# A change to a kernel

A Trainium2 kernel in raw Bass. Each change is traced through the code before it is run; then its result is given, and at the end why.

## The inputs

From the reference program:

~~~python
D_MODEL = 1024
BATCH = 1
SEQ = 256
DEPTH = 2
CHUNK = 64
HG_HEADS = 4
HG_DK = 128
HG_W = HG_HEADS * HG_DK
RET_HEADS = 4
RET_DK = 128
RET_DV = 256
RET_QK = RET_HEADS * RET_DK
RET_V = RET_HEADS * RET_DV
ML_HEADS = 4
ML_DK = 128
ML_DV = 256
ML_QK = ML_HEADS * ML_DK
ML_V = ML_HEADS * ML_DV
CONV_W = 4
D_FF = 4 * D_MODEL
EPS = 1e-6
GATE_CAP = 15.0
ROPE_BASE = 10000.0
N_EVEN = (DEPTH + 1) // 2
N_ODD = DEPTH // 2
EVEN_IN = 4 * HG_W + 2 * RET_QK + 2 * RET_V
EVEN_OUT = HG_W + RET_V
ODD_IN = 2 * ML_QK + 2 * ML_V + 2 * ML_HEADS
DEPTH_2 = 1
N_HEADS_ATTN = 8
HEAD_DIM = 64
ATTN_WIDTH = N_HEADS_ATTN * HEAD_DIM
MOBA_BLOCK = 256
MOBA_TOPK = 3
Q_CHUNK = 32
ROPE_THETA = 500000.0
ROT_DIM = HEAD_DIM // 4
CONV_WIDTH = 512
CONV_K = 3
N_BRANCH = 2
IN_COLS = 3 * ATTN_WIDTH + 3 * CONV_WIDTH + N_BRANCH * D_MODEL
N_GROUPS = 4
EXPERTS_PER_GROUP = 8
N_EXPERTS = N_GROUPS * EXPERTS_PER_GROUP
TOPK_IN_GROUP = 2
D_EXPERT = 512
MOE_BLOCK = 128
N_MOD = 6
def setup_inputs(seed=0):
    out = dict(first_inputs(seed))
    for name, value in second_inputs(seed + 1).items():
        if name != "x":
            out[name + "_2"] = value
    return out
def setup_inputs(seed=0):
    import zlib
    import numpy as np
    out = dict(_drawn_inputs(seed))
    spreads = {}
    factors = {'hg_lower_bound': 2.865,
     'od_conv_b': 6.742,
     'b_ada_2': 5.265,
     'g_norm1_2': 8.0,
     'g_norm2_2': 35.877,
     'g_q_2': 64.0,
     'g_k_2': 64.0,
     'conv_b_2': 64.0,
     'b_rg_2': 64.0,
     'b_re_2': 64.0,
     'w_pa_2': 3.709}
    for name, (base, spread) in spreads.items():
        noise = np.random.default_rng([zlib.crc32(name.encode()), seed]).standard_normal(out[name].shape)
        drawn = base * np.exp(spread * noise) if base else spread * noise
        out[name] = __import__('jax').numpy.asarray(drawn.astype(out[name].dtype))
    for name, factor in factors.items():
        out[name] = (out[name] * factor).astype(out[name].dtype)
    return out
~~~

## The kernel

This version passes the check below. Parts that the changes do not touch are left out, as marked.

~~~python
from contextlib import ExitStack
import numpy as np
import concourse.bass as bass
from concourse import mybir
F32 = mybir.dt.float32
ALU = mybir.AluOpType
ACT = mybir.ActivationFunctionType
AX = mybir.AxisListType
P = 128
T = 256
TT = T // P
D = 1024
# ... lines 13 to 15 left out
NB = 512
# ... lines 17 to 21 left out
NE, NG, EG, DE = 32, 4, 8, 512
GCAP = 15.0
SLOTS = 3
WSLOTS = 4
BW = 4096
# ... lines 27 to 44 left out
C_ID = 0
# ... lines 46 to 56 left out
M_DEC = M_LEV + 8 * P
M_CS = M_DEC + 4 * 3 * P
M_END = M_CS + 4 * 64
R_G = 0
# ... lines 61 to 65 left out
R_C = 104
R_END = 112
# ... lines 68 to 76 left out
AR_END = 14592
CAP = 32
GRP = 4
# ... lines 80 to 93 left out
def shape_constants():
# ... lines 95 to 109 left out
    for tt in range(TT):
# ... lines 111 to 122 left out
    for h in range(4):
        lg = np.log1p(-np.exp2(-5.0 - h))
        at = M_DEC + h * 3 * P
        diag = np.where(s <= t, np.exp(lg * (t - s)), 0.0)
        mix[:, at:at + P] = diag
        mix[:, at + P:at + 2 * P] = np.exp(lg * (t + P - s))
        mix[:, at + 2 * P:at + 3 * P] = diag
    inv = (10000.0 ** (-np.arange(64, dtype=np.float32) / np.float32(64))).astype(np.float32)
    ang = (pos[:, None] * inv[None, :]).astype(np.float32)
    for tt in range(TT):
# ... lines 133 to 135 left out
def block_program(nc, A, out):
    ctx = ExitStack()
    with ctx:
        sems = {}
        def sem(name):
            if name not in sems:
                sems[name] = ctx.enter_context(nc.semaphore(name))
            return sems[name]
        def sb(name, *shape):
            return ctx.enter_context(nc.sbuf_tensor(name, list(shape), F32))
        def sb_i(name, *shape):
            return ctx.enter_context(nc.sbuf_tensor(name, list(shape), mybir.dt.int32))
        X = sb("x_rows", P, TT, D)
        XH = sb("normalised", P, TT * D + KT * T)
        XN = XH[:, 0:TT * D].rearrange("p (t n) -> p t n", t=TT)
        HT = XH[:, TT * D:TT * D + KT * T].rearrange("p (k t) -> p k t", k=KT)
        PR = sb("proj_rows", P, TT, 10 * NB)
        W = sb("weights", P, WSLOTS, BW)
        AR = sb("arena", P, AR_END)
        GA = sb("ga_rows", P, 2, D)
        CK = sb("constants", P, C_KEEP)
        GC = sb("g_cols", P, R_END)
        BC = sb("b_ada_cols", P, 48)
        MC = sb("mod_cols", P, 4, KT)
        GM = sb("gain_cols", P, 2, KT)
        ST = sb("stats", P, 256)
        HN = sb("head_gains", P, 128 + 256 + 256 + 128)
        RB = sb("router_bias", P, NG + NE)
        WR = sb("router_weights", P, KT, NG + NE)
        WG = sb("gate_weights", P, KT, 8)
        G4 = sb("gate_bias", 4, 4)
        PS = ctx.enter_context(nc.psum_tensor("PS", [P, 8, NB], F32))
        GB = PR[:, 0, 0:D]
        def ar(at, *shape):
            n = int(np.prod(shape))
            v = AR[:, at:at + n]
            if len(shape) == 1:
                return v
            names = "abcd"[:len(shape)]
            return v.rearrange(f"p ({' '.join(names)}) -> p {' '.join(names)}",
                               **{c: k for c, k in zip(names[:-1], shape[:-1])})
        K1 = 1024
        QT, KTT, BT = ar(0, 4, T), ar(K1, 4, T), ar(2 * K1, 4, T)
        EX = [ar((3 + i) * K1, K1) for i in range(2)]
        QS = [ar((5 + i) * K1, 4, T) for i in range(2)]
# ... lines 181 to 186 stand in the diff
        BO = ar(10 * K1, 512)
        LF = ar(5 * K1, 2, 512)
        RR = XN[:, :, :]
        RT = ar(0, 8, T)
        PT = ar(2 * K1, 4, 3 * P)
        HB = ar(4 * K1, 2 * K1)
        YT = ar(8 * K1, 12, T)
        CR = ar(11 * K1, 8 * (T + 3))
        CRv = CR.rearrange("p (a b) -> p a b", a=8)
        CT = ar(0, 8, T)
        HBW = ar(6 * K1, 4, 3 * P)
        GR = AR[0:4, 4 * K1:6 * K1].rearrange("p (a b) -> p a b", a=8)
        T2 = ar(0, 8, T)
        AS = ar(2 * K1, AH, 3 * P)
        APT = ar(5 * K1, 24, P)
        UT = ar(8 * K1, 4 * (T + 2))
        UTv = UT.rearrange("p (a b) -> p a b", a=4)
        BGT = ar(9 * K1 + 16, 4, T)
        YBT = ar(10 * K1 + 16, 4, T)
        YAT = ar(11 * K1 + 16, 4, T)
# ... lines 207 to 221 left out
        def row_sums(b):
            at = (GA[:, :, :].rearrange("p a b -> p (a b)"), PR[:, 1, 3072:5120],
                  XH[:, 0:TT * D])[(b >= B_OD_IN) + (b >= B_IN2)]
            return [at[:, i * 512:(i + 1) * 512].rearrange("p (k t) -> p k t", k=4) for i in range(4)]
# ... lines 226 to 254 left out
        CS = ST[:, 104:112]
        IDN = CK[:, C_ID:C_ID + P]
        ONE = CK[:, C_ONE:C_ONE + P]
        def colb(ap, n):
            return ap.unsqueeze(2).to_broadcast([P, ap.shape[1], n])
        def midb(ap, n):
            return ap.unsqueeze(1).to_broadcast([P, n, ap.shape[1]])
        def moe_slot(j):
# ... lines 263 to 269 left out
            at = AR_END - (WSLOTS + 4 - s) * BW
            return AR[:, at:at + BW]
# ... lines 272 to 277 left out
            return 16 * (b // SLOTS + 1)
        def n_type(w, at):
            return w[:, bass.ds(at, NB)].rearrange("(k p) n -> p k n", p=P)
        def k_type(w, at):
            return w[bass.ds(at, NB), :].rearrange("(k p) n -> p k n", p=P)
        def wn(s):
            return W[:, s, :].rearrange("p (k n) -> p k n", k=KT)
        def wk(s):
            return W[:, s, :].rearrange("p (k n) -> p k n", k=4)
        ROW_LOADS = [(R_G + 8 * (2 * l + i), 0, A["norm_g"][l, 2 * i].rearrange("(k p) -> k p", p=P))
                     for l in range(2) for i in range(2)]
        ROW_LOADS += [
            (R_CW, 0, A["od_conv_w"][0].rearrange("j (k p) -> (j k) p", p=P)),
            (R_CB, 0, A["od_conv_b"].rearrange("a (k p) -> (a k) p", p=P)),
            (R_G1, 0, A["g_norm1_2"].rearrange("a (k p) -> (a k) p", p=P)),
            (R_G2, 0, A["g_norm2_2"].rearrange("a (k p) -> (a k) p", p=P)),
            (R_CW2, 0, A["conv_w_2"][0].rearrange("j (k p) -> (j k) p", p=P)),
            (R_CB2, 0, A["conv_b_2"].rearrange("a (k p) -> (a k) p", p=P)),
            (R_C, 0, A["c_2"].rearrange("a (k p) -> (a k) p", p=P)),
            (0, P, A["b_ada_2"].rearrange("a (k p) -> (a k) p", p=P)),
# ... lines 298 to 304 stand in the diff
            ld("head_in", HN[:, 384:640], A["od_ml_norm_g"][0].partition_broadcast(P))
            ld("head_in", HN[:, 640:704], A["g_q_2"][0].partition_broadcast(P))
            ld("head_in", HN[:, 704:768], A["g_k_2"][0].partition_broadcast(P))
            ld("router_in", RB[:, 0:NG], A["b_rg_2"][0].partition_broadcast(P))
            ld("router_in", RB[:, NG:NG + NE], A["b_re_2"][0].partition_broadcast(P))
            ld("router_in", WR[:, :, 0:NG], A["w_rg_2"][0].rearrange("(k p) n -> p k n", p=P))
            ld("router_in", WR[:, :, NG:NG + NE], A["w_re_2"][0].rearrange("(k p) n -> p k n", p=P))
            ld("gate_in", WG[:, :, :], A["od_w_in"][0, :, 6 * NB:6 * NB + 8].rearrange("(k p) n -> p k n", p=P))
            for g in range(2):
                ld("gate_in", G4[:, g:g + 1], A["od_gate_b"][0, g].rearrange("(h a) -> h a", a=1))
        block = ctx.enter_context(nc.Block())
        @block.sync
        def _(sp):
            def load(b, src):
                s = slot_of(b)
                if b >= SLOTS:
                    sp.wait_ge(sem("block_used"), b - SLOTS + 1)
                sp.dma_start(W[:, s, :].rearrange("p (k n) -> p k n", n=src.shape[2]), src)\
# ... lines 323 to 328 stand in the diff
                sp.dma_start(dst, src).then_inc(sem(name), 16)
            w1f = A["w1_2"][0].rearrange("e d f -> (e d) f")
            w3f = A["w3_2"][0].rearrange("e d f -> (e d) f")
            w2f = A["w2_2"][0].rearrange("e d f -> (e d) f")
            def expert_load(j):
                q, kind, x = j // QB, j % QB // GRP, j % GRP
                e = q * GRP + x
                src = (w1f[e * D:(e + 1) * D], w3f[e * D:(e + 1) * D], w2f[e * DE:(e + 1) * DE])[kind]
                sp.dma_start(moe_slot(j), src.rearrange("(p k) n -> p (k n)", p=P))\
                  .then_inc(sem(f"slot{moe_block_slot(j)}_full"), 16)
# ... lines 339 to 347 stand in the diff
                    small_loads(ld)
            for b in range(EV_OUT):
                load(B_EV_OUT + b, k_type(A["ev_w_out"][0], b * NB))
            def mlp_loads(l, base):
                w1, w2 = A["mlp_w1"][l], A["mlp_w2"][l]
                for b in range(MLP_B):
                    if b < NGRP:
                        load(base + b, n_type(w1, b * NB))
                    else:
                        load(base + b, k_type(w2, (b - NGRP) * NB))
                    if l == 0 and b == 2:
                        ld("ga_in", GA[:, 0, :], A["b_ada_2"][0, 2 * D:3 * D].partition_broadcast(P))
                        ld("ga_in", GA[:, 1, :], A["b_ada_2"][0, 5 * D:6 * D].partition_broadcast(P))
                    if 3 <= b < 3 + ADA:
                        j = ADA * l + b - 3
                        sp.wait_ge(sem("ada_free"), j + 1)
                        sp.dma_start(AW, n_type(A["w_ada_2"][0], j * NB)).then_inc(sem("ada_full"), 16)
            mlp_loads(0, B_MLP0)
            for b in range(OD_IN):
                load(B_OD_IN + b, n_type(A["od_w_in"][0], b * NB))
# ... lines 368 to 378 left out
            def slot_free(j, before):
                sp.wait_ge(sem("block_used"), before + (B_MOE + (j - NSLOT) // GRP * GRP + GRP))
            def last_load(x, half):
                e, at = NE - GRP + x, slice(half * NB, (half + 1) * NB)
                src = w2f[e * DE:(e + 1) * DE].rearrange("(p k) n -> p k n", p=P)
                dst = moe_slot(MOE_BLOCKS - GRP + x).rearrange("p (k n) -> p k n", k=4)
                sp.dma_start(dst[:, :, at], src[:, :, at]).then_inc(sem(f"last{half}_full"), 16)
# ... lines 386 to 395 left out
            sp.wait_ge(sem("block_used"), B_PB + 1)
            expert_load(0)
            expert_load(1)
            sp.wait_ge(sem("block_used"), B_IN2_AT[9] + 1)
            expert_load(2)
            expert_load(3)
            sp.wait_ge(sem("mg_T"), 4)
            expert_load(4)
            expert_load(5)
            for c in range(2):
                sp.wait_ge(sem("block_used"), B_WO + c + 1)
                expert_load(6 + c)
            sp.wait_ge(sem("h2_raw"), 4)
            expert_load(8)
            round_loads(NSLOT, 0)
            n_rounds = rounds(sp)
            with sp.If(n_rounds > 1):
                with sp.Fori(1, n_rounds) as r:
                    sp.wait_ge(sem("block_used"), r * MOE_BLOCKS + B_MOE)
                    round_loads(0, r * MOE_BLOCKS)
            out_v = out[0].rearrange("(t p) n -> p t n", p=P)
            for half in range(2):
                at = slice(half * NB, (half + 1) * NB)
                for tt in range(TT):
                    sp.wait_ge(sem(f"x_final{tt}"), half + 1)
                    sp.dma_start(out_v[:, tt, at], X[:, tt, at]).then_inc(sem("out_stored"), 16)
            sp.wait_ge(sem("out_stored"), 64)
        @block.gpsimd
        def _(pool):
# ... lines 425 to 433 left out
            def norm_powers(n):
                for tt in range(TT):
                    power(tt, tt + 1, D, "x_sq", 2 * n + tt + 1)
# ... lines 437 to 493 left out
        def _(pe):
            mm = nc.tensor.matmul
            def quad(bank, srcs):
                for j, s in enumerate(srcs):
                    last = nc.tensor.transpose(PS[:, bank, j * P:(j + 1) * P], s, IDN)
                return last
            def transpose_stream(n):
                for q in range(4):
# ... lines 502 to 504 left out
                    quad(4 + q, [XN[:, tt, (4 * half + j) * P:(4 * half + j + 1) * P] for j in range(4)])\
                        .then_inc(sem("xT_ready"), 1)
            def open_rows(tt):
                for half in range(2):
                    mm(PS[:, 2 * tt + half, :], IDN, X[:, tt, half * NB:(half + 1) * NB],
                       start=True, stop=False, skip_group_check=True)
            proj_n = [0]
            def proj_block(b, norm=None):
# ... lines 513 to 516 left out
                for tt in range(TT):
                    if norm is not None:
                        pe.wait_ge(sem("hT_ready"), 4 * norm + 2 * tt + 2)
                    for k in range(KT):
                        last = mm(PS[:, 2 * (n % 2) + tt, :], HT[:, k, tt * P:(tt + 1) * P], wn(s)[:, k, :],
# ... lines 522 to 524 left out
            def seven_block(b):
# ... lines 526 to 532 left out
                def product(at, lhs, rhs, first):
                    for k in range(4):
                        last = mm(at, lhs[:, k, :], rhs[:, k, :], start=(first and k == 0), stop=(k == 3),
# ... lines 536 to 553 left out
                proj_n[0] += 1
            def modulation(l):
                pe.wait_ge(sem("ada_sum"), ADA * (l + 1))
                pe.wait_ge(sem("y_rows"), 2 * l + 1)
                for j in range(4):
                    for n in range(4):
                        mm(PS[:, 7, 4 * j + n:4 * j + n + 1], AC[:, j, n * P:(n + 1) * P], ONE[:, 0:1],
                           start=True, stop=True)
                for j in range(2):
                    last = mm(PS[:, j, :], ONE, AC[:, 4 + j, :], start=True, stop=True)
                last.then_inc(sem("mod_raw"), 1)
            def out_block(b, lhs, k0, first, last_k, bank=0, mark=True):
                s = slot_of(b)
                pe.wait_ge(sem(f"slot{s}_full"), fulls(b))
                for tt in range(TT):
                    for kk in range(4):
                        for n in range(2):
                            last = mm(PS[:, bank + 2 * tt + n, :], lhs[:, k0 + kk, tt * P:(tt + 1) * P],
                                      wk(s)[:, kk, n * NB:(n + 1) * NB],
                                      start=(first and kk == 0), stop=(last_k and kk == 3))
# ... lines 574 to 585 stand in the diff
            pe.wait_ge(sem("proj_taken"), 1)
            for tt in range(TT):
                last = quad(4 + tt, [PR[:, tt, h * P:(h + 1) * P] for h in range(4)])
            last.then_inc(sem("hg_qT_raw"), 1)
            seven_block(B_EV_IN + 2)
            pe.wait_ge(sem("hg_f"), 1)
# ... lines 592 to 597 stand in the diff
            pe.wait_ge(sem("hg_kT"), 2)
            for tt in range(TT):
                for h in range(4):
                    last = mm(PS[:, 6 + tt, h * P:(h + 1) * P], LF[:, tt, h * P:(h + 1) * P],
                              CK[:, C_TRI:C_TRI + P], start=True, stop=True)
            last.then_inc(sem("hg_b_raw"), 1)
            def level(n):
                if n == 0:
                    pe.wait_ge(sem("hg_qT"), 2)
                    q, k = QT, KTT
                else:
                    pe.wait_ge(sem("hg_qs"), n)
                    pe.wait_ge(sem("hg_ks"), n)
                    q, k = QS[(n - 1) % 2], KS[(n - 1) % 2]
                if n >= 2:
                    pe.wait_ge(sem("hg_masked"), n - 1)
                bank = 4 + 2 * (n % 2)
                if n == 8:
                    for h in range(4):
                        last = mm(PS[:, bank, h * P:(h + 1) * P], k[:, h, 0:P], q[:, h, P:T],
                                  start=True, stop=True)
                else:
                    for tt in range(TT):
                        for h in range(4):
# ... lines 622 to 627 stand in the diff
                if b == 4:
                    pe.wait_ge(sem("hg_bT"), 2)
                for n in levels:
                    level(n)
            seven_block(B_EV_IN + 8)
            pe.wait_ge(sem("hg_masked"), 8)
            pe.wait_ge(sem("hg_s01"), 1)
            for tt in range(TT):
                for h in range(4):
                    o = PS[:, 6 + tt, h * P:(h + 1) * P]
                    last = mm(o, SC[:, 4 * tt + h, :], PR[:, tt, 2 * NB + h * P:2 * NB + (h + 1) * P],
                              start=True, stop=(tt == 0))
                    if tt:
                        last = mm(o, S01[:, h, :], PR[:, 0, 2 * NB + h * P:2 * NB + (h + 1) * P],
                                  start=False, stop=True)
            last.then_inc(sem("mix_out"), 1)
            pe.wait_ge(sem("rope_done"), 1)
            for tt in range(TT):
                if tt:
                    pe.wait_ge(sem("ret_T"), 2)
# ... lines 648 to 651 left out
            def mixed_T(quads, ready, values_):
                for (bank, tt, col, _), value in zip(quads, values_):
                    pe.wait_ge(sem(ready), value)
                    quad(bank, [PR[:, tt, col + j * P:col + (j + 1) * P] for j in range(4)])\
                        .then_inc(sem("mix_T_raw"), 1)
            def scores(lhs, waits):
                for h in range(4):
                    pe.wait_ge(sem(waits[h][0]), waits[h][1])
                    mm(PS[:, 4 + h, 0:T], lhs[:, 4 + h, 0:P], lhs[:, h, 0:T], start=True, stop=True)
                    mm(PS[:, 4 + h, T:T + P], lhs[:, 4 + h, P:T], lhs[:, h, P:T], start=True, stop=True)\
                        .then_inc(sem("score_raw"), 1)
            def values(col, n, dens=None):
                pe.wait_ge(sem("score_p"), 4 * n)
                for tt in range(TT):
                    for h in range(4):
                        v = slice(col + h * RV_D, col + (h + 1) * RV_D)
                        o = PS[:, 4 + 2 * tt + h // 2, (h % 2) * RV_D:(h % 2 + 1) * RV_D]
                        parts = [(PT[:, h, 0:P], 0)] if tt == 0 else [(PT[:, h, P:2 * P], 0), (PT[:, h, 2 * P:3 * P], 1)]
                        for i, (left, st) in enumerate(parts):
                            last = mm(o, left, PR[:, st, v], start=(i == 0), stop=(i == len(parts) - 1))
                        if dens is not None:
                            for i, (left, st) in enumerate(parts):
                                last = mm(dens[:, 4 * tt + h:4 * tt + h + 1], left, ONE[:, 0:1],
# ... lines 675 to 685 left out
            def mlp(l, base, norm):
                transpose_stream(norm)
                pe.wait_ge(sem("hT_ready"), 4 * norm + 4)
                for g in range(NGRP):
# ... lines 690 to 694 left out
                    for j in range(4):
                        for k in range(KT):
                            last = mm(PS[:, 4 + 2 * h + j // 2, (j % 2) * T:(j % 2 + 1) * T],
# ... lines 698 to 702 left out
                def product(bank, g, lhs, k0, rows, rhs):
                    for i in range(2):
                        last = mm(PS[:, bank, :], lhs[:, k0 + i, rows], rhs[:, i, :],
# ... lines 706 to 732 left out
            for g in range(2):
                for k in range(KT):
                    last = mm(PS[0:4, 7, g * T:(g + 1) * T], WG[:, k, 4 * g:4 * g + 4], HT[:, k, :],
# ... lines 736 to 747 left out
            for j, row in enumerate((3, 6)):
                for tt in range(TT):
                    last = mm(PS[:, 4, 8 * j + 4 * tt:8 * j + 4 * tt + 4], GR[:, row, tt * P:(tt + 1) * P],
                              IDN[0:4, 0:4], start=True, stop=True)
            last.then_inc(sem("acol_raw"), 1)
            for h in range(4):
                last = mm(PS[:, 5 + h // 2, (h % 2) * T:(h % 2 + 1) * T], CK[0:4, C_SEL + h * P:C_SEL + (h + 1) * P],
# ... lines 755 to 780 left out
            def logits(h):
# ... lines 782 to 785 left out
                mm(PS[:, bank, 0:P], T2[pr, h // 2, 0:P], T2[pr, 4 + h // 2, 0:P], start=True, stop=True)
                mm(PS[:, bank, P:3 * P], T2[pr, h // 2, P:T], T2[pr, 4 + h // 2, 0:T], start=True, stop=True)\
# ... lines 788 to 800 left out
            for tt in range(TT):
                for h in range(AH):
                    o = PS[:, 6 + tt, h * AD:(h + 1) * AD]
                    v = slice(1024 + h * AD, 1024 + (h + 1) * AD)
                    for st in range(tt + 1):
                        last = mm(o, APT[:, 3 * h + tt + st, :], PR[:, st, v], start=(st == 0), stop=(st == tt))
# ... lines 807 to 836 left out
            pe.wait_ge(sem("x_new"), 9)
# ... lines 838 to 840 left out
            for tt in range(TT):
                for k in range(KT):
                    if k % 4 == 0:
                        pe.wait_ge(sem("hT_ready"), 20 + 2 * tt + k // 4 + 1)
                    last = mm(PS[:, 4, tt * 64:tt * 64 + NG + NE], HT[:, k, tt * P:(tt + 1) * P], WR[:, k, :],
                              start=(k == 0), stop=(k == KT - 1))
            last.then_inc(sem("router_raw"), 1)
            pe.wait_ge(sem("x_new"), 10)
# ... lines 849 to 855 left out
            mm(PS[:, 4, 0:NE], CK[:, C_CAU:C_CAU + P], SEL[:, 0, :], start=True, stop=True)
            mm(PS[:, 4, NE:2 * NE], ONE, SEL[:, 0, :], start=True, stop=False)
            mm(PS[:, 4, NE:2 * NE], CK[:, C_CAU:C_CAU + P], SEL[:, 1, :], start=False, stop=True)
            mm(PS[:, 4, 64:64 + NE], ONE, SEL[:, 0, :], start=True, stop=False)
            mm(PS[:, 4, 64:64 + NE], ONE, SEL[:, 1, :], start=False, stop=True).then_inc(sem("places_raw"), 1)
            pe.wait_ge(sem("h2_rows"), 4)
            n_rounds = rounds(pe)
            def gather():
                for dt in range(KT):
                    for tt in range(TT):
                        last = mm(PS[:, 6 + dt // 4, (dt % 4) * P:(dt % 4 + 1) * P], H2R[:, tt, dt * P:(dt + 1) * P],
# ... lines 867 to 869 left out
            def scatter(half, last_quad=False):
                for tt in range(TT):
                    last = mm(PS[:, 2 * tt + half, :], SWT[:, tt * P:(tt + 1) * P], YSB[:, half * NB:(half + 1) * NB],
# ... lines 873 to 875 left out
            def quad_of_experts(q, r):
# ... lines 877 to 886 left out
                for kind in range(2):
# ... lines 888 to 890 left out
                    for k in range(KT):
                        for x in range(GRP):
                            w = moe_slot(q * QB + kind * GRP + x).rearrange("p (k n) -> p k n", k=KT)
                            last = mm(PS[CAP * x:CAP * (x + 1), 4 + kind, :], XG[:, k, CAP * x:CAP * (x + 1)],
# ... lines 895 to 902 left out
                for j in range(4):
                    last = nc.tensor.transpose(PS[:, 4, j * P:(j + 1) * P], HIDR[:, j * P:(j + 1) * P], IDN)
                last.then_inc(sem("ex_T"), 1)
                pe.wait_ge(sem("ex_weights"), n + 1)
                for tt in range(TT):
                    last = nc.tensor.transpose(PS[:, 5, tt * P:(tt + 1) * P],
                                               SELW[:, tt, :, :].rearrange("p e c -> p (e c)"), IDN)
# ... lines 910 to 916 left out
                for half in range(2):
# ... lines 918 to 921 left out
                    for kk in range(4):
                        for x in range(GRP):
                            w = moe_slot(q * QB + 2 * GRP + x).rearrange("p (k n) -> p k n", k=4)
                            last = mm(PS[CAP * x:CAP * (x + 1), 6 + half, :], HIDT[:, kk, CAP * x:CAP * (x + 1)],
# ... lines 926 to 940 left out
        def _(act):
            a = nc.scalar.activation
            chain = [0]
            def link(ins):
                chain[0] += 1
                ins.then_inc(sem("act_step"), 1)
                act.wait_ge(sem("act_step"), chain[0])
            n_proj = [0]
            def evac(cols, func, scale=1.0):
                n = n_proj[0]
                act.wait_ge(sem("block_used"), PROJ_BLOCKS[n] + 1)
                src = PS[:, 2 * (n % 2):2 * (n % 2) + 2, :]
                a(PR[:, :, cols:cols + NB], src, func, scale=scale).then_inc(sem("proj_taken"), 1)
                n_proj[0] += 1
                act.wait_ge(sem("proj_taken"), n + 1)
            def part(b, i):
                m, n = SEVEN.index(b), PROJ_BLOCKS.index(b)
                bank = 2 * (n % 2)
                at = (0, 512, T, 768)[i]
                src = PS[:, bank + 1, T:NB] if i == 1 else PS[:, bank, 0:T]
                act.wait_ge(sem("proj_part"), 5 * m + i + 1)
                a(part_rows(b)[:, at:at + T], src, ACT.Copy).then_inc(sem("part_read"), 1)
            def parts(b):
                for i in range(4):
                    part(b, i)
            def finish(b, cols, func=ACT.Copy, scale=1.0):
                m, n = SEVEN.index(b), PROJ_BLOCKS.index(b)
                act.wait_ge(sem("part_sum"), m + 1)
                act.wait_ge(sem("block_used"), b + 1)
                last = a(PR[:, 1, cols:cols + T], PS[:, 2 * (n % 2), 0:T], func, scale=scale)
                if func != ACT.Copy or scale != 1.0:
                    top, low = PR[:, 0, cols:cols + NB], PR[:, 1, cols + T:cols + NB]
                    a(top, top, func, scale=scale)
                    last = a(low, low, func, scale=scale)
                last.then_inc(sem("proj_taken"), 1)
                n_proj[0] += 1
# ... lines 977 to 993 stand in the diff
            parts(B_EV_IN + 1)
            finish(B_EV_IN + 1, NB, ACT.Sigmoid)
            part(B_EV_IN + 2, 0)
            part(B_EV_IN + 2, 1)
            act.wait_ge(sem("hg_qT_raw"), 1)
            for tt in range(TT):
                a(QT[:, :, tt * P:(tt + 1) * P], PS[:, 4 + tt, :].rearrange("p (h t) -> p h t", h=4), ACT.Copy)\
                    .then_inc(sem("hg_qT"), 1)
            part(B_EV_IN + 2, 2)
            act.wait_ge(sem("hg_f"), 1)
            a(LF, PR[:, :, NB:2 * NB], ACT.Ln).then_inc(sem("hg_lf"), 1)
            part(B_EV_IN + 2, 3)
            part(B_EV_IN + 3, 0)
# ... lines 1007 to 1018 stand in the diff
                a(EX[(n - 1) % 2], EX[(n - 1) % 2], ACT.Exp).then_inc(sem("hg_exp"), 1)
            def even_evac(b):
                evac(b * NB, *kinds[b])
            for levels, b in (((1, 2, 3, 4), 4), ((5, 6), 5), ((7, 8), 6), ((), 7)):
                for n in levels:
                    level_exp(n)
                even_evac(b)
            act.wait_ge(sem("hg_prod"), 9)
            a(S01, PS[:, 4, :].rearrange("p (h t) -> p h t", h=4), ACT.Copy).then_inc(sem("hg_s01"), 1)
            parts(B_EV_IN + 8)
            finish(B_EV_IN + 8, 8 * NB, ACT.Silu)
            def squares(src, dst, wait, v, name):
                act.wait_ge(sem(wait), v)
                a(dst, src, ACT.Square).then_inc(sem(name), 1)
            squares(PS[:, 6:8, :], HB[:, 0:1024].rearrange("p (a b) -> p a b", a=2), "mix_out", 1, "mix_sq")
            for q in range(4):
                tt, half = q // 2, q % 2
                act.wait_ge(sem("ret_T_raw"), q + 1)
                a(RT[:, 4 * half:4 * half + 4, tt * P:(tt + 1) * P],
                  PS[:, 4 + half, :].rearrange("p (h t) -> p h t", h=4), ACT.Copy).then_inc(sem("ret_T"), 1)
            parts(B_EV_IN + 9)
            finish(B_EV_IN + 9, 9 * NB, ACT.Silu)
            n_mix = [0]
            def mix_evac(quads):
                for bank, tt, _, tile0 in quads:
                    n_mix[0] += 1
                    act.wait_ge(sem("mix_T_raw"), n_mix[0])
                    a(YT[:, tile0:tile0 + 4, tt * P:(tt + 1) * P],
                      PS[:, bank, :].rearrange("p (h t) -> p h t", h=4), ACT.Copy).then_inc(sem("mix_T"), 1)
# ... lines 1048 to 1050 left out
            def mlp(l, base):
                for g in range(NGRP):
# ... lines 1053 to 1062 left out
                    a(hid, hid, ACT.Square).then_inc(sem("hid_ready"), 1)
                act.wait_ge(sem("y_part"), 6 * l + 1)
                a(YA1, PS[:, 0, :], ACT.Copy).then_inc(sem("y_p1"), 1)
            n_y, n_norm = [0], [0]
            n_y = [0]
            def next_norm():
                n_norm[0] += 1
                stream_squares(n_norm[0])
            def y_square():
                n = n_y[0]
                for tt in range(TT):
# ... lines 1074 to 1077 left out
                    a(XN[:, tt, :].rearrange("p (a b) -> p a b", a=2), PS[:, 2 * tt:2 * tt + 2, :], ACT.Square,
                      accum_out=ST[:, 2 + tt:3 + tt]).then_inc(sem("y_sq"), 1)
                n_y[0] += 1
                next_norm()
            def mlp_square(l):
                for tt in range(TT):
                    act.wait_ge(sem("y_rows"), 2 * l + tt + 1)
                    a(YSQ[tt], XN[:, tt, :], ACT.Square, accum_out=ST[:, 2 + tt:3 + tt]).then_inc(sem("y_sq"), 1)
# ... lines 1086 to 1089 left out
            evac(0, ACT.Copy)
# ... lines 1091 to 1102 left out
            for q in range(4):
                tt, half = q // 2, q % 2
                act.wait_ge(sem("conv_T_raw"), q + 1)
                a(CRv[:, 4 * half:4 * half + 4, 3 + tt * P:3 + (tt + 1) * P],
                  PS[:, 4 + q, :].rearrange("p (h t) -> p h t", h=4), ACT.Copy).then_inc(sem("conv_T"), 1)
# ... lines 1108 to 1116 left out
            a(CT, CT, ACT.Silu).then_inc(sem("conv_done"), 1)
# ... lines 1118 to 1121 left out
            a(XN[:, :, :], HB.rearrange("p (a b) -> p a b", a=2), ACT.Square).then_inc(sem("mix_sq"), 1)
# ... lines 1123 to 1128 left out
            evac(0, ACT.Copy)
# ... lines 1130 to 1133 left out
            a(HB.rearrange("p (a b) -> p a b", a=2), PR[:, :, 0:1024], ACT.Square).then_inc(sem("mix_sq"), 1)
# ... lines 1135 to 1138 left out
            for q in range(4):
                tt, half = q // 2, q % 2
                act.wait_ge(sem("qk_T_raw"), q + 1)
                a(T2[:, 4 * half:4 * half + 4, tt * P:(tt + 1) * P],
                  PS[:, 4 + q, :].rearrange("p (h t) -> p h t", h=4), ACT.Copy).then_inc(sem("qk_T"), 1)
            finish(IN[3], 3 * NB)
            parts(IN[4])
            def logit_exps(h):
                a(AS[:, h, 0:P], AS[:, h, 0:P], ACT.Exp, bias=ST[:, 32 + h:33 + h], scale=AD ** -0.5,
                  accum_out=ST[:, 48 + h:49 + h]).then_inc(sem("at_exp"), 1)
                a(AS[:, h, P:3 * P], AS[:, h, P:3 * P], ACT.Exp, bias=ST[:, 40 + h:41 + h], scale=AD ** -0.5,
                  accum_out=ST[:, 56 + h:57 + h]).then_inc(sem("at_exp"), 1)
# ... lines 1151 to 1165 left out
            for q in range(6):
                act.wait_ge(sem("at_pT_raw"), q + 1)
                a(APT[:, 4 * q:4 * q + 4, :], PS[:, 4 + q % 4, :].rearrange("p (h t) -> p h t", h=4), ACT.Copy)\
                    .then_inc(sem("at_pT"), 1)
            parts(IN[6])
            for tt in range(TT):
                act.wait_ge(sem("u_T_raw"), tt + 1)
                a(UTv[:, :, 2 + tt * P:2 + (tt + 1) * P], PS[:, 4 + tt, :].rearrange("p (h t) -> p h t", h=4),
                  ACT.Copy).then_inc(sem("u_T"), 1)
# ... lines 1175 to 1179 left out
            for tt in range(TT):
                act.wait_ge(sem("ya_T_raw"), tt + 1)
                a(YAT[:, :, tt * P:(tt + 1) * P], PS[:, 4 + tt, :].rearrange("p (h t) -> p h t", h=4), ACT.Copy)\
                    .then_inc(sem("ya_T"), 1)
            for tt in range(TT):
                act.wait_ge(sem("u_T_raw"), tt + 3)
                a(BGT[:, :, tt * P:(tt + 1) * P], PS[:, 6 + tt, :].rearrange("p (h t) -> p h t", h=4), ACT.Copy)\
# ... lines 1187 to 1191 left out
            for half in range(2):
                for tt in range(TT):
                    act.wait_ge(sem("mg_T_raw"), 2 * half + tt + 1)
                    a(MT[:, 4 * half:4 * half + 4, tt * P:(tt + 1) * P],
                      PS[:, 4 + 2 * tt + half, :].rearrange("p (h t) -> p h t", h=4), ACT.Copy)\
                        .then_inc(sem("mg_T"), 1)
            stream_squares(5)
            for q in range(4):
                tt, half = q // 2, q % 2
                act.wait_ge(sem("h2_raw"), q + 1)
                a(H2R[:, tt, :].rearrange("t (k p) -> t p k", k=KT)[:, half * 64:(half + 1) * 64, :],
                  PS[:, 4 + q, :].rearrange("t (p k) -> t p k", k=KT), ACT.Copy).then_inc(sem("h2_rows"), 1)
# ... lines 1204 to 1208 left out
            def take_gather(n):
                act.wait_ge(sem("ex_gather"), n * 2 + 1)
                a(XG[:, 0:4, :], PS[:, 6, :].rearrange("p (k t) -> p k t", k=4), ACT.Copy).then_inc(sem("ex_xg0"), 1)
            def quad_of_experts(n, last_quad):
                act.wait_ge(sem("block_used"), n * QB + (B_MOE + GRP))
                a(SGU, PS[:, 4, :], ACT.Silu).then_inc(sem("ex_silu"), 1)
                act.wait_ge(sem("ex_T"), n + 1)
                a(HIDT, PS[:, 4, :].rearrange("p (k t) -> p k t", k=4), ACT.Copy).then_inc(sem("ex_hT"), 1)
# ... lines 1217 to 1223 left out
            for half in range(2):
                act.wait_ge(sem(f"moe_half{half}"), n_rounds * TT)
                a(X[:, 0, half * NB:(half + 1) * NB], PS[:, half, :], ACT.Copy).then_inc(sem("x_final0"), 1)
        @block.vector
        def _(dve):
            v = nc.vector
            chain = [0]
            def link(ins):
                chain[0] += 1
                ins.then_inc(sem("dve_step"), 1)
                dve.wait_ge(sem("dve_step"), chain[0])
            def tell(ins, name, value):
                ins.then_inc(sem(name), 1)
                dve.wait_ge(sem(name), value)
            rstd_n = [0]
            def rstd():
                rstd_n[0] += 1
                dve.wait_ge(sem("rstd_ready"), rstd_n[0])
            norm_n = [0]
            def norm(gain, shift=None):
                n = norm_n[0]
                for tt in range(TT):
# ... lines 1246 to 1253 stand in the diff
                    dst = HT[:, 4 * half:4 * half + 4, tt * P:(tt + 1) * P]
                    src = PS[:, 4 + q, :].rearrange("p (k t) -> p k t", k=4)
                    if shift is None:
                        v.tensor_tensor(dst, src, colb(gain[:, 4 * half:4 * half + 4], P), ALU.mult)\
                            .then_inc(sem("hT_ready"), 1)
                    else:
                        for j in range(4):
                            k = 4 * half + j
                            last = v.tensor_scalar(dst[:, j, :], src[:, j, :], gain[:, k:k + 1], shift[:, k:k + 1],
                                                   ALU.mult, ALU.add)
                        last.then_inc(sem("hT_ready"), 1)
                norm_n[0] += 1
            def residual(r):
                dve.wait_ge(sem("gain_in"), 16 * (r + 1))
                for tt in range(TT):
                    rstd()
                    xn = XN[:, tt, :].rearrange("p (a b) -> p a b", a=2)
                    y = xn if r % 2 else PS[:, 2 * tt:2 * tt + 2, :]
                    link(v.scalar_tensor_tensor(xn, y, ST[:, 2 + tt:3 + tt],
                                                GB.rearrange("p (a b) -> p a b", a=2), ALU.mult, ALU.mult))
                    tell(v.tensor_tensor(X[:, tt, :], X[:, tt, :], XN[:, tt, :], ALU.add), "x_new", 2 * r + tt + 1)
# ... lines 1275 to 1283 left out
            def col_sums(b):
# ... lines 1285 to 1287 left out
                t2, t3, _ = product_sums(m)
# ... lines 1289 to 1296 left out
            def last_sum(b):
                m = SEVEN.index(b)
                t2, _, t4 = product_sums(m)
# ... lines 1300 to 1310 left out
            def modulation(l):
                dve.wait_ge(sem("mod_raw"), l + 1)
                link(v.tensor_tensor(MC[:, 2 * l:2 * l + 2, :].rearrange("p a b -> p (a b)"), PS[:, 7, 0:16],
                                     BC[:, 24 * l:24 * l + 16], ALU.add))
# ... lines 1315 to 1318 left out
            def head_norm(src, sq, groups, width, g, gate, tmp, name, value, gate_at=None):
                v.tensor_reduce(ST[:, 16:16 + groups], sq, AX.X, ALU.add).then_inc(sem("sums_ready"), 1)
                rstd()
                link(v.tensor_tensor(tmp, src, colb(ST[:, 16:16 + groups], width), ALU.mult))
# ... lines 1323 to 1331 left out
            norm(GC[:, R_G:R_G + 8])
# ... lines 1333 to 1362 left out
            dve.wait_ge(sem("hg_qT"), 2)
# ... lines 1364 to 1389 left out
            def masked(n):
                dve.wait_ge(sem("hg_prod"), n + 1)
                bank = 4 + 2 * (n % 2)
                src = PS[:, bank:bank + 2, :].rearrange("p b (h t) -> p (b h) t", h=4)
                mask = midb(MX[:, M_LEV + n * P:M_LEV + (n + 1) * P], 8)
                if n == 0:
                    tell(v.tensor_tensor(SC, src, mask, ALU.mult), "hg_masked", 1)
                else:
                    t = TMP.rearrange("p (g t) -> p g t", g=8)
                    link(v.tensor_tensor(t, src, mask, ALU.mult))
# ... lines 1400 to 1438 left out
            norm(GC[:, R_G + 8:R_G + 16])
            def hidden_sums(l, g):
# ... lines 1441 to 1443 left out
                at = slice(2 * g, 2 * g + 2)
                link(v.tensor_tensor(S3[:, at, :], a11, a21, ALU.subtract))
                link(v.tensor_tensor(a21, a21, a22, ALU.add))
                link(v.tensor_tensor(S2[:, at, :], a21, a11, ALU.subtract))
                v.tensor_tensor(S4[:, at, :], a12, S2[:, at, :], ALU.subtract).then_inc(sem("hid_sums"), 1)
# ... lines 1449 to 1460 left out
            def ada_sums(j):
                dve.wait_ge(sem("ada_full"), 16 * (j + 1))
                acc = AC[:, j % ADA, :]
                link(v.tensor_scalar(acc, AW[:, 0, :], CS[:, 0:1], None, ALU.mult))
                for k in range(1, KT):
                    step = v.scalar_tensor_tensor(acc, AW[:, k, :], CS[:, k:k + 1], acc, ALU.mult, ALU.add)
# ... lines 1467 to 1471 left out
            def mlp_rows(l, base):
# ... lines 1473 to 1475 left out
                v.tensor_tensor(XN[:, 0, 0:NB], YA1, PS[:, 1, :], ALU.add)
# ... lines 1477 to 1479 left out
                link(v.tensor_tensor(XN[:, 0, NB:D], YA1, PS[:, 3, :], ALU.add))
                dve.wait_ge(sem("y_part"), p0 + 5)
                tell(v.tensor_tensor(XN[:, 0, NB:D], XN[:, 0, NB:D], PS[:, 4, :], ALU.add), "y_rows", 2 * l + 1)
                dve.wait_ge(sem("y_part"), p0 + 6)
                link(v.tensor_tensor(YA1, YA1, PS[:, 5, :], ALU.add))
                link(v.tensor_tensor(XN[:, 1, NB:D], YA1, PS[:, 3, :], ALU.add))
                dve.wait_ge(sem("block_used"), base + MLP_B)
                tell(v.tensor_tensor(XN[:, 1, 0:NB], YA1, PS[:, 6, :], ALU.add), "y_rows", 2 * l + 2)
            def mlp(l, base):
                if l == 0:
                    dve.wait_ge(sem("c_silu"), 1)
# ... lines 1491 to 1502 left out
            norm(GC[:, R_G + 16:R_G + 24])
# ... lines 1504 to 1521 left out
            for c in range(8):
                if c % 4 == 0:
                    dve.wait_ge(sem("conv_T"), 3 + c // 4)
                def tap(j, c=c):
                    return GC[:, R_CW + 8 * j + c:R_CW + 8 * j + c + 1]
                link(v.tensor_scalar(CT[:, c, :], CRv[:, c, 0:T], tap(0), GC[:, R_CB + c:R_CB + c + 1],
# ... lines 1528 to 1543 left out
            for at in (0, T):
                link(v.tensor_tensor(HBW[:, :, at:at + P], HBW[:, :, at:at + P],
# ... lines 1546 to 1559 left out
            head_norm(HB.rearrange("p (g d) -> p g d", g=8),
                      XN[:, :, :].rearrange("p a (g d) -> p (a g) d", d=256), 8, RV_D, HN[:, 384:640], gate,
                      HB.rearrange("p (g d) -> p g d", g=8), "od_y", 1, gate_at=EV_IN + OD_IN)
            residual(2)
            norm(GC[:, R_G + 24:R_G + 32])
# ... lines 1565 to 1567 left out
            for i in range(2):
                link(v.scalar_tensor_tensor(GM[:, i, :], MC[:, 2 * i + 1, :], 1.0,
                                            GC[:, (R_G1, R_G2)[i]:(R_G1, R_G2)[i] + 8], ALU.add, ALU.mult))
# ... lines 1571 to 1578 left out
            v.tensor_reduce(ST[:, 128:160], HB.rearrange("p (g d) -> p g d", d=AD), AX.X, ALU.add)\
# ... lines 1580 to 1609 left out
            for h in range(AH):
# ... lines 1611 to 1613 left out
                if h % 4 == 3:
                    hs = slice(h - 3, h + 1)
                    top = ST[:, 32:48].rearrange("p (a h) -> p a h", a=2)[:, :, hs]
                    link(v.tensor_reduce(top[:, 0, :], AS[:, hs, 0:P], AX.X, ALU.max))
                    link(v.tensor_reduce(top[:, 1, :], AS[:, hs, P:3 * P], AX.X, ALU.max))
# ... lines 1619 to 1639 left out
            for c in range(4):
                def tap2(j, c=c):
                    return GC[:, R_CW2 + 4 * j + c:R_CW2 + 4 * j + c + 1]
                y = YBT[:, c, :]
                link(v.tensor_scalar(y, UTv[:, c, 0:T], tap2(0), GC[:, R_CB2 + c:R_CB2 + c + 1],
# ... lines 1645 to 1668 left out
            def gated_residual(waits):
                for tt in range(TT):
                    dve.wait_ge(sem(waits[tt][0]), waits[tt][1])
                    y = PS[:, 2 * tt:2 * tt + 2, :].rearrange("p a b -> p (a b)")
                    link(v.tensor_tensor(XN[:, tt, :], y, GA[:, 0, :], ALU.mult))
                    tell(v.tensor_tensor(X[:, tt, :], X[:, tt, :], XN[:, tt, :], ALU.add), "x_new", 9 + tt)
# ... lines 1675 to 1684 left out
            def st(at, a, b, c=1):
                at += 128
                flat = scratch[:, at:at + a * b * c]
# ... lines 1688 to 1690 left out
            def first_max(x, width, mx, hot):
                link(v.tensor_reduce(mx, x, AX.X, ALU.max))
                link(v.tensor_tensor(hot, x, colb(mx, width), ALU.is_equal))
                link(v.tensor_tensor(hot, hot, midb(CK[:, C_FIRST:C_FIRST + width], TT), ALU.mult))
                link(v.tensor_reduce(ST[:, 140:142], hot, AX.X, ALU.max))
# ... lines 1696 to 1705 left out
            link(v.tensor_reduce(le, sel, AX.X, ALU.add))
# ... lines 1707 to 1723 left out
            link(v.tensor_reduce(ST[:, 0:1], PS[:, 4, 64:64 + NE], AX.X, ALU.max))
            places(0)
            link(v.tensor_scalar(ST[:, 4:12], CK[:, C_STEP:C_STEP + T // CAP], ST[:, 0:1], None, ALU.is_lt))
            link(v.tensor_reduce(ST[:, 1:2], ST[:, 4:12], AX.X, ALU.add))
# ... lines 1728 to 1730 left out
            link(v.tensor_reduce(ST[:, 100:102], ST[:, 80:88].rearrange("p (t g) -> p t g", t=TT), AX.X, ALU.add))
# ... lines 1732 to 1775 left out
            for half in range(2):
                dve.wait_ge(sem(f"moe_half{half}"), n_rounds * TT)
                v.tensor_copy(X[:, 1, half * NB:(half + 1) * NB], PS[:, 2 + half, :]).then_inc(sem("x_final1"), 1)
# ... lines 1779 to 1782 left out
def kernel(**inputs):
# ... lines 1784 to 1791 left out
    for name, a in arrays.items():
        A[name[3:]] = nc.dram_tensor(name, a.shape, F32, kind="ExternalInput").ap()
# ... lines 1794 to 1797 left out
~~~

## The check

Each version is built for the chip and then run in the instruction-level simulator with its race detector on. The run must end, and the outputs must be finite and agree with the reference within bounds. A version can fail by a data race, a semaphore race, a deadlock, NaN or inf, wrong values, a read of memory that it has not written, or a refusal by the build. The simulator fills memory that was never written with NaN and refuses most reads of bytes that still belong to an earlier tile. The race detector takes semaphore waits and drains, with what follows from them, as order. Queue order serves between TensorE's matmuls and transposes, except in the row-tile case below; on another engine it does not order a compute instruction's write after an earlier compute instruction's read, whatever the distance. It also counts as data races, when nothing orders them, two engines on one PSUM bank and 32-partition quadrant, reads included; two matmuls from different row tiles of one tiling mode into one bank and quadrant; and two Pool instructions in which different Q7 cores both read or both write the same 16 partitions, the cores being counted from each operand's start partition. A wait on an engine's compute instruction covers its earlier compute instructions. Most reads of SBUF or PSUM bytes last written under another tensor's name are refused, padding included.

## Change 1, to the kernel above

~~~diff
--- before.py
+++ after.py
@@ -181,6 +181,7 @@
         KS = [ar((7 + i) * K1, 4, T) for i in range(2)]
         SC = ar(9 * K1, 8, P)
         TMP = ar(10 * K1, K1)
+        ROWS = ar(9 * K1, 2 * P)
         S01 = ar(11 * K1, 4, P)
         MX = ar(11 * K1 + 512, M_END)
         LB = ar(3 * K1, 3, 512)
@@ -298,7 +299,7 @@
         ]
         def row_loads(queue, loads):
             for at, col, src in loads:
-                queue.dma_start(AR[at:at + src.shape[0], col:col + P], src).then_inc(sem("rows_in"), 16)
+                queue.dma_start(ROWS[at:at + src.shape[0], col:col + P], src).then_inc(sem("rows_in"), 16)
         def small_loads(ld):
             ld("head_in", HN[:, 0:128], A["ev_hg_norm_g"][0].partition_broadcast(P))
             ld("head_in", HN[:, 128:384], A["ev_ret_norm_g"][0].partition_broadcast(P))
@@ -323,6 +324,7 @@
                   .then_inc(sem(f"slot{s}_full"), 16)
             xv = A["x"][0].rearrange("(t p) n -> p t n", p=P)
             sp.dma_start(IDN, A["keep"][:, 0:P]).then_inc(sem("const_in"), 16)
+            sp.dma_start(ROWS[0:8, 0:P], ROW_LOADS[0][2]).then_inc(sem("row0_in"), 16)
             for tt in range(TT):
                 sp.dma_start(X[:, tt, :], xv[:, tt, :]).then_inc(sem(f"x{tt}_in"), 16)
             def ld(name, dst, src):
@@ -339,9 +341,9 @@
             for b in range(EV_IN):
                 load(B_EV_IN + b, n_type(A["ev_w_in"][0], b * NB))
                 if b == 0:
-                    row_loads(nc.sync, ROW_LOADS[7:])
                     ld("lb_in", LB, A["hg_lower_bound"].partition_broadcast(P))
-                elif b == 1:
+                elif b == 2:
+                    row_loads(nc.sync, ROW_LOADS[1:])
                     ld("mix_in", MX, A["mix"])
                     ld("mix_in", CK[:, P:C_KEEP], A["keep"][:, P:C_KEEP])
                 elif b == 3:
@@ -574,12 +576,17 @@
                     if last_k and mark and tt == 0:
                         last.then_inc(sem("y_tile0"), 1)
                 last.then_inc(sem("block_used"), 1)
+            def idle_products(n, rhs):
+                for _ in range(n):
+                    mm(PS[:, 3, 0:rhs.shape[1]], IDN, rhs, start=True, stop=True)
             pe.wait_ge(sem("const_in"), 16)
+            idle_products(3, IDN)
+            pe.wait_ge(sem("row0_in"), 16)
+            nc.tensor.transpose(PS[:, 0, 0:8], ROWS[0:8, 0:P], IDN[0:8, 0:8]).then_inc(sem("cols_ready"), 1)
+            pe.wait_ge(sem("x0_in"), 16)
+            idle_products(1, X[:, 0, 0:NB])
             transpose_stream(0)
-            pe.wait_ge(sem("rows_in"), 16 * len(ROW_LOADS))
-            nc.tensor.transpose(PS[:, 0, 0:R_END], AR[0:R_END, 0:P], IDN[0:R_END, 0:R_END])
-            nc.tensor.transpose(PS[:, 1, 0:48], AR[0:48, P:2 * P], IDN[0:48, 0:48])\
-                .then_inc(sem("cols_ready"), 1)
+            idle_products(2, X[:, 0, 0:NB])
             pe.wait_ge(sem("cols_taken"), 1)
             proj_block(B_EV_IN, 0)
             seven_block(B_EV_IN + 1)
@@ -592,6 +599,11 @@
             for tt in range(TT):
                 last = quad(6 + tt, [PR[:, tt, NB + h * P:NB + (h + 1) * P] for h in range(4)])
             last.then_inc(sem("hg_fT_raw"), 1)
+            pe.wait_ge(sem("rows_in"), 16 * (len(ROW_LOADS) - 1))
+            pe.wait_ge(sem("hg_qT"), 2)
+            nc.tensor.transpose(PS[:, 4, 0:R_END], ROWS[0:R_END, 0:P], IDN[0:R_END, 0:R_END])
+            nc.tensor.transpose(PS[:, 5, 0:48], ROWS[0:48, P:2 * P], IDN[0:48, 0:48])\
+                .then_inc(sem("cols_ready"), 1)
             seven_block(B_EV_IN + 3)
             pe.wait_ge(sem("mix_in"), 32)
             pe.wait_ge(sem("hg_lf"), 1)
@@ -622,6 +634,7 @@
                             last = mm(PS[:, bank + tt, h * P:(h + 1) * P], k[:, h, tt * P:(tt + 1) * P],
                                       q[:, h, tt * P:(tt + 1) * P], start=True, stop=True)
                 last.then_inc(sem("hg_prod"), 1)
+            pe.wait_ge(sem("cols_taken"), 2)
             level(0)
             for b, levels in ((4, (1, 2)), (5, (3, 4)), (6, (5, 6)), (7, (7, 8))):
                 proj_block(B_EV_IN + b)
@@ -977,17 +990,14 @@
                 act.wait_ge(sem("proj_taken"), n + 1)
             def stream_squares(n):
                 for tt in range(TT):
-                    if n == 0:
-                        act.wait_ge(sem(f"x{tt}_in"), 16)
-                    else:
-                        act.wait_ge(sem("x_new"), 2 * (n - 1) + tt + 1)
+                    act.wait_ge(sem("x_new"), 2 * (n - 1) + tt + 1)
                     a(XN[:, tt, :], X[:, tt, :], ACT.Square, accum_out=ST[:, tt:tt + 1]).then_inc(sem("x_sq"), 1)
-            row_loads(nc.scalar, ROW_LOADS[:7])
-            stream_squares(0)
+            act.wait_ge(sem("x0_in"), 16)
+            a(XN[:, 0, :], X[:, 0, :], ACT.Square, accum_out=ST[:, 0:1]).then_inc(sem("x_sq"), 1)
             act.wait_ge(sem("cols_ready"), 1)
-            link(a(GC[:, :], PS[:, 0, 0:R_END], ACT.Copy))
-            a(BC[:, :], PS[:, 1, 0:48], ACT.Copy).then_inc(sem("cols_taken"), 1)
-            a(CS, GC[:, R_C:R_C + 8], ACT.Silu).then_inc(sem("c_silu"), 1)
+            a(GC[:, 0:8], PS[:, 0, 0:8], ACT.Copy).then_inc(sem("cols_taken"), 1)
+            act.wait_ge(sem("x1_in"), 16)
+            a(XN[:, 1, :], X[:, 1, :], ACT.Square, accum_out=ST[:, 1:2]).then_inc(sem("x_sq"), 1)
             act.wait_ge(sem("lb_shifted"), 1)
             a(LB, LB, ACT.Exp).then_inc(sem("lb_exp"), 1)
             evac(0, ACT.Silu)
@@ -1007,12 +1017,16 @@
             part(B_EV_IN + 3, 1)
             finish(B_EV_IN + 2, 2 * NB)
             part(B_EV_IN + 3, 2)
+            act.wait_ge(sem("cols_ready"), 2)
+            link(a(GC[:, 8:R_END], PS[:, 4, 8:R_END], ACT.Copy))
+            a(BC[:, :], PS[:, 5, 0:48], ACT.Copy).then_inc(sem("cols_taken"), 1)
             part(B_EV_IN + 3, 3)
             act.wait_ge(sem("hg_b_raw"), 1)
             for tt in range(TT):
                 a(BT[:, :, tt * P:(tt + 1) * P], PS[:, 6 + tt, :].rearrange("p (h t) -> p h t", h=4), ACT.Copy)\
                     .then_inc(sem("hg_bT"), 1)
             finish(B_EV_IN + 3, 3 * NB, ACT.Silu)
+            a(CS, GC[:, R_C:R_C + 8], ACT.Silu).then_inc(sem("c_silu"), 1)
             kinds = {4: (ACT.Copy, 1.0), 5: (ACT.Copy, QK ** -0.5), 6: (ACT.Copy, 1.0), 7: (ACT.Copy, 1.0)}
             def level_exp(n):
                 act.wait_ge(sem("hg_diff"), n)
@@ -1246,8 +1260,8 @@
                     rstd()
                     v.tensor_scalar(XN[:, tt, :], X[:, tt, :], ST[:, tt:tt + 1], None, ALU.mult)\
                         .then_inc(sem("xn_ready"), 1)
-                if n == 0:
-                    dve.wait_ge(sem("cols_taken"), 1)
+                if n < 2:
+                    dve.wait_ge(sem("cols_taken"), n + 1)
                 for q in range(4):
                     tt, half = q // 2, q % 2
                     dve.wait_ge(sem("xT_ready"), 4 * n + q + 1)
~~~

### Trace

1. Hunks in order.
- A view `ROWS = ar(9 * K1, 2 * P)` is added: arena columns 9216 to 9471.
- `row_loads` targets ROWS instead of AR columns 0 to 255.
- SP gains a load of `ROW_LOADS[0]` with `row0_in`.
- The remaining row loads and the mix loads go to b == 2 on SP.
- PE: `idle_products` into bank 3, an 8-row transpose into bank 0, the wide transposes moved to banks 4 and 5 after `hg_fT_raw`, and a wait `cols_taken` >= 2 before `level(0)`.
- ACT: squares of norm 0 written out, GC copied in two parts, BC and CS later.
- DVE: `norm` waits `cols_taken` n + 1 for n < 2.

2. Space of ROWS. The columns 9216..9471 lie inside SC (9216..10239). KS[1] ends at 9216, TMP begins at 10240, LB ends at 4608 and LF at 6144, so SC is the only printed early-phase name there. Is SC written while ROWS is live? Its writer is `masked(0)`, after `dve.wait_ge(sem("hg_prod"), n + 1)`. `hg_prod` 1 comes from `level(0)` on PE, behind both ROWS transposes in PE order, and the wait covers earlier PE instructions. The DMA writes are behind `row0_in` and `rows_in`, waited on PE before those transposes. The order is closed by those waits. `part_rows` and `product_sums` are defined in left-out lines, so their addresses cannot be checked.

3. Bytes of ROWS. `ROW_LOADS[0]` is `(R_G + 0, 0, norm_g[0,0])`, shape [8,128], to rows 0..7. Rows 8, 16 and 24 follow from the other gains, then conv 4*8 rows, 8, 8, 8, then 12 and 4, then 8: 32+32+8+8+8+12+4+8 = 112 = R_END. `b_ada` fills rows 0..47 in columns P..2P. So `ROWS[0:R_END, 0:P]` and `ROWS[0:48, P:2 * P]` are fully written. Rows 0..7 are covered by PE's earlier `row0_in` 16 and the rest by `16 * (len(ROW_LOADS) - 1)`, exactly the number of loads in `ROW_LOADS[1:]`. The DMA skill page warns against reading a partial count of a shared semaphore; the total is waited for here. The first transpose reads only rows 0..7, columns 0..127, which the later loads do not touch.

4. SP progress. Loads for b = 0, 1, 2 take no `block_used` wait because SLOTS = 3, so row and mix loads issue before `load(3)` waits for block 0. PE's waits for `rows_in` and `mix_in` 32 need nothing from later blocks. No cycle arises here.

5. PE start. After `const_in`, three products of IDN with IDN write PS bank 3 columns 0..127; `rhs.shape[1]` is 128. Next the transpose writes PS[:, 0, 0:8] with an 8x8 identity, out [128,8], legal. Then, after `x0_in`, products write 512 columns, one whole bank. Does anything else touch bank 3? `transpose_stream` uses `4 + q`, projection 0 uses banks 0 and 1, and bank 3 is next written by the second projection block, again PE, with start. No engine reads the idle results. Every such matmul spans rows from partition 0, so no second row tile shares a bank. X[:, 0] is only read; its first writer is `residual` on DVE, far behind PE results that it waits on. This settles bank 3 and X.

6. First column handoff. ACT: wait `x0_in`, square 0, wait `cols_ready` 1, copy GC[:, 0:8], `cols_taken` 1, wait `x1_in`, square 1. PE gives `cols_ready` 1 before `transpose_stream(0)`, so it does not depend on `x_sq`. PE waits `cols_taken` 1 before `proj_block` rewrites bank 0. DVE norm 0 reads `GC[:, R_G:R_G + 8]` after `cols_taken` 1. Pool's power waits `x_sq` 1 then 2, still incremented in tt order. DVE's reads of X and its rewriting of XN follow ACT through `rstd`, which is after each square and so after each x load. ACT's X reads have their own `x{tt}_in` waits.

7. `stream_squares` without the n == 0 arm: printed calls use `n_norm[0]` starting from 1, and 5. For n = 1 it waits `x_new` 1 and 2, as before. Nothing calls it with 0 in the printed lines.

8. Late transposes into banks 4 and 5. Their previous contents are `hg_qT_raw` quads, read by ACT into QT with `hg_qT` 1, 2. PE waits `hg_qT` 2 before writing. Could DVE still read banks 4 or 5 from norm 0? Those reads precede `hT_ready`, which `proj_block(…, 0)` waits for up to 4. Meanwhile the neighbouring f quads sit in banks 6 and 7, and projections in 0..3. ACT's copies read bank 4 columns 8..111 and bank 5 columns 0..47 after `cols_ready` 2. PE's next write of banks 4 and 5 is `level(0)`, `bank = 4 + 2 * 0`, behind `pe.wait_ge(sem("cols_taken"), 2)`. The `hg_b_raw` products between use banks 6 and 7. The bank conflict question is closed by that wait.

9. Deadlock on the pair. ACT waits `cols_ready` 2 after `part(B_EV_IN + 3, 2)`. PE increments it before `seven_block(B_EV_IN + 3)`, so by the time that part exists the value is 2. PE's `hg_qT` 2 comes from ACT after parts 0 and 1 of block 2, whose `seven_block` is already issued ahead. PE's `cols_taken` 2 needs ACT to pass parts 0..2 of block 3, whose PE products precede the wait. ACT then goes on to `part(…, 3)` and `hg_b_raw`, which PE emits before that wait. Each edge points backward in program order.

10. Counts. `cols_ready` is raised only by PE, `cols_taken` only by ACT; the second PE increment follows `hg_qT`, hence `cols_taken` 1. No wait for 1 can be met by a different engine's increment.

11. Later readers. `link` orders the GC copy before ACT's own CS read of `GC[:, R_C:R_C + 8]`. The BC copy carries `cols_taken` 2, covering GC as well. DVE norm 1 waits 2, ahead of the MLP, where `c_silu` 1 guards CS. BC is read in `modulation` afterwards. The second-half gains, conv taps and G1/G2 come after norm 1. Is ST 104:112 disturbed by the later CS write? CS was formerly held from the start until `ada_sums`, so a write by another instruction in that span would have corrupted it; reads there of other data are likewise excluded. Pool's left-out lines could read GC or BC, but nothing printed shows it.

12. Weighing. No fault appears in the printed lines. The riskiest access is the parking of ROWS within SC's space through `seven_block(1)` and `(2)`, closed by `masked(0)` waiting `hg_prod` 1; the next is ACT's read of banks 4 and 5, closed by `cols_taken` 2. The remaining doubt is unseen arena users. The forecast is that the version passes, with values unchanged.

Verdict before the run: it passes the check (chance of passing: 88 in 100).

### Result

The version passed the check. It also gave the right result on a Trainium2 chip.

## Why change 1 passed

A near version failed with a semaphore race:

~~~text
SemaphoreRace: SP (I-60) increments semaphore 101:rows_in from 16 to 32 and is not ordered after PE (I-863)'s wait for it >= 16, which can be met by SP (I-53) (incremented it to 16) and also by this update: on hardware the wait may pass after either.
~~~

From that version to this one:

~~~diff
--- before.py
+++ after.py
@@ -325,5 +325,5 @@
             xv = A["x"][0].rearrange("(t p) n -> p t n", p=P)
             sp.dma_start(IDN, A["keep"][:, 0:P]).then_inc(sem("const_in"), 16)
-            row_loads(nc.sync, ROW_LOADS[:1])
+            sp.dma_start(ROWS[0:8, 0:P], ROW_LOADS[0][2]).then_inc(sem("row0_in"), 16)
             for tt in range(TT):
                 sp.dma_start(X[:, tt, :], xv[:, tt, :]).then_inc(sem(f"x{tt}_in"), 16)
@@ -582,5 +582,5 @@
             pe.wait_ge(sem("const_in"), 16)
             idle_products(3, IDN)
-            pe.wait_ge(sem("rows_in"), 16)
+            pe.wait_ge(sem("row0_in"), 16)
             nc.tensor.transpose(PS[:, 0, 0:8], ROWS[0:8, 0:P], IDN[0:8, 0:8]).then_inc(sem("cols_ready"), 1)
             pe.wait_ge(sem("x0_in"), 16)
@@ -600,5 +600,5 @@
                 last = quad(6 + tt, [PR[:, tt, NB + h * P:NB + (h + 1) * P] for h in range(4)])
             last.then_inc(sem("hg_fT_raw"), 1)
-            pe.wait_ge(sem("rows_in"), 16 * len(ROW_LOADS))
+            pe.wait_ge(sem("rows_in"), 16 * (len(ROW_LOADS) - 1))
             pe.wait_ge(sem("hg_qT"), 2)
             nc.tensor.transpose(PS[:, 4, 0:R_END], ROWS[0:R_END, 0:P], IDN[0:R_END, 0:R_END])
~~~

The version passes because the one row load that PE needs early has a semaphore of its own. SP issues `ROW_LOADS[0]` with `.then_inc(sem("row0_in"), 16)`, and PE waits `pe.wait_ge(sem("row0_in"), 16)` before the 8-row transpose. The later loads, `row_loads(nc.sync, ROW_LOADS[1:])`, raise `rows_in`, and its only printed wait is for their full total, `16 * (len(ROW_LOADS) - 1)`.

The near version put that first load on `rows_in` too and waited for 16 there. The message names the pair: SP (I-60) raises `rows_in` "from 16 to 32" and is not ordered after PE (I-863)'s wait, which either SP (I-53) or this update can meet. I-53 is likely the `ROW_LOADS[:1]` load. No wait on SP holds the later row loads back until PE has passed or until the first load has raised the semaphore. The deciding rule is the message's: a wait must not be one that an unordered later increment can also meet. The DMA page gives the chip's side: two DMAs in flight on one semaphore can fill a count before the first has landed, so the transpose could read stale rows.

The reuse of banks 4 and 5 is held by PE's `hg_qT` 2 wait before the transposes and its `cols_taken` 2 wait before `level(0)`.

The trace in hindsight. The forecast was right. Step 3 decided it: it separates `row0_in` from `rows_in`, counts the total over `ROW_LOADS[1:]`, and cites the warning about partial counts on a shared semaphore. Its sum of 112 rows recounts correctly.

Step 10 checks increments of `cols_ready` and `cols_taken` but not of `rows_in`; step 3 had covered that.



Step 2 rested on left-out arena users, step 11 on left-out accesses to GC, BC and ST. Step 11's argument about ST 104:112 leaned on what the earlier kernel held there, not on a printed line. The simulator pass settles those doubts for the checker; the chip run reports the right result there.

To carry over. When a change lets a consumer start after the first of several DMAs, check that this DMA has its own semaphore, or that later increments are ordered after the consumer's wait or after this DMA's own increment; a partial count on a shared semaphore is the thing to look for.
